# A change to a kernel

A Trainium2 kernel in Tile. Each change is traced through the code before it is run; then its result is given, and at the end why.

## The inputs

From the reference program:

~~~python
D_MODEL = 1024
BATCH = 1
SEQ = 256
DEPTH = 2
D_MIX = D_MODEL
N_ATTN_HEADS = 8
HEAD_DIM = 64
D_ATTN = N_ATTN_HEADS * HEAD_DIM
D_LRU = D_MIX - D_ATTN
N_LRU_BLOCKS = 8
LRU_BLOCK = D_LRU // N_LRU_BLOCKS
CONV_WIDTH = 4
LRU_C = 8.0
DILATED_PATTERNS = ((128, 1), (512, 4), (2048, 16))
N_BUCKETS = 32
MAX_DISTANCE = 2048
D_IN = 3 * D_ATTN + 2 * D_LRU
D_FF_DENSE = 2816
N_EXPERTS = 8
TOP_K = 2
D_FF_EXPERT = 3584
N_DENSE = (DEPTH + 1) // 2
N_MOE = DEPTH // 2
DEEPNORM_ALPHA = (2.0 * DEPTH) ** 0.25
DEEPNORM_BETA = (8.0 * DEPTH) ** -0.25
LN_EPS = 1e-5
RMS_EPS = 1e-6
NEG_INF = -1e30
kernel_name = 'hybrid_rglru_dilated_attn_moe'
f32 = jnp.float32
_drawn_inputs = setup_inputs
def setup_inputs(seed: int = 0) -> dict:
    key = jax.random.key(seed)
    ks = jax.random.split(key, 24)
    nrm = lambda k, shape, scale: jax.random.normal(k, shape, f32) * scale
    a0 = jax.random.uniform(ks[9], (DEPTH, D_LRU), f32, minval=0.9, maxval=0.999)
    s0 = a0 ** (1.0 / LRU_C)
    return {
        'x': nrm(ks[0], (BATCH, SEQ, D_MODEL), 1.0),
        'w_in': nrm(ks[1], (DEPTH, D_MODEL, D_IN), D_MODEL ** -0.5),
        'conv_w': nrm(ks[2], (DEPTH, CONV_WIDTH, 1, D_LRU), CONV_WIDTH ** -0.5),
        'conv_b': nrm(ks[3], (DEPTH, D_LRU), 0.01),
        'w_a': nrm(ks[4], (DEPTH, N_LRU_BLOCKS, LRU_BLOCK, LRU_BLOCK), LRU_BLOCK ** -0.5),
        'b_a': nrm(ks[5], (DEPTH, D_LRU), 0.01),
        'w_x': nrm(ks[6], (DEPTH, N_LRU_BLOCKS, LRU_BLOCK, LRU_BLOCK), LRU_BLOCK ** -0.5),
        'b_x': nrm(ks[7], (DEPTH, D_LRU), 0.01),
        'lru_lambda': jnp.log(s0) - jnp.log1p(-s0),
        'rel_bias': nrm(ks[8], (N_BUCKETS, N_ATTN_HEADS), 0.5),
        'g_attn': 1.0 + nrm(ks[10], (DEPTH, D_ATTN), 0.02),
        'g_lru': 1.0 + nrm(ks[11], (DEPTH, D_LRU), 0.02),
        'w_out': nrm(ks[12], (DEPTH, D_MIX, D_MODEL), D_MIX ** -0.5 * DEEPNORM_BETA),
        'ln1_g': 1.0 + nrm(ks[13], (DEPTH, D_MODEL), 0.02),
        'ln1_b': nrm(ks[14], (DEPTH, D_MODEL), 0.01),
        'ln2_g': 1.0 + nrm(ks[15], (DEPTH, D_MODEL), 0.02),
        'ln2_b': nrm(ks[16], (DEPTH, D_MODEL), 0.01),
        'ffn_w_gate': nrm(ks[17], (N_DENSE, D_MODEL, D_FF_DENSE), D_MODEL ** -0.5),
        'ffn_w_up': nrm(ks[18], (N_DENSE, D_MODEL, D_FF_DENSE), D_MODEL ** -0.5),
        'ffn_w_down': nrm(ks[19], (N_DENSE, D_FF_DENSE, D_MODEL), D_FF_DENSE ** -0.5 * DEEPNORM_BETA),
        'router_w': nrm(ks[20], (N_MOE, D_MODEL, N_EXPERTS), D_MODEL ** -0.5),
        'moe_w_gate': nrm(ks[21], (N_MOE, N_EXPERTS, D_MODEL, D_FF_EXPERT), D_MODEL ** -0.5),
        'moe_w_up': nrm(ks[22], (N_MOE, N_EXPERTS, D_MODEL, D_FF_EXPERT), D_MODEL ** -0.5),
        'moe_w_down': nrm(ks[23], (N_MOE, N_EXPERTS, D_FF_EXPERT, D_MODEL), D_FF_EXPERT ** -0.5 * DEEPNORM_BETA),
    }
def setup_inputs(seed=0):
    import zlib
    import numpy as np
    out = dict(_drawn_inputs(seed))
    spreads = {}
    factors = {'b_a': 22.949, 'b_x': 8.0, 'g_attn': 6.386, 'g_lru': 11.953}
    for name, (base, spread) in spreads.items():
        noise = np.random.default_rng([zlib.crc32(name.encode()), seed]).standard_normal(out[name].shape)
        drawn = base * np.exp(spread * noise) if base else spread * noise
        out[name] = __import__('jax').numpy.asarray(drawn.astype(out[name].dtype))
    for name, factor in factors.items():
        out[name] = (out[name] * factor).astype(out[name].dtype)
    return out
~~~

## The kernel

This version passes the check below. Parts that the changes do not touch are left out, as marked.

~~~python
import math
from contextlib import ExitStack
import concourse.bass as bass
import concourse.tile as tile
from concourse import mybir
from concourse.bass import ds
from concourse._compat import with_exitstack
F32 = mybir.dt.float32
F32R = mybir.dt.float32r
I32 = mybir.dt.int32
AF = mybir.ActivationFunctionType
ALU = mybir.AluOpType
AX = mybir.AxisListType
P = 128
D = 1024
S = 256
H = 8
DA = 512
DIN = 2560
FD = 2816
FE = 3584
E = 8
DEPTH = 2
ALPHA = (2.0 * DEPTH) ** 0.25
LN_EPS = 1e-5
RMS_EPS = 1e-6
GELU_C = math.sqrt(2.0 / math.pi)
KC = D // P
UNSEL = 1024.0
NHI = 4
SLOT = {"wb": 0, "uc": 1, "qT": 2, "kT": 3, "rg": 4, "ig": 5, "av": 6, "th": 7, "gt": 8, "tg": 9,
# ... lines 32 to 37 stand in the diff
class WeightStream:
    def __init__(self, tc, pool, units):
        self.nc = tc.nc
        self.units = units
        self.loaded = 0
        self.n_hi = 0
        self.n_lo = 0
        self.taken = 0
# ... lines 46 to 71 stand in the diff
    def _split_tile(self, i, kind):
        slot = self.ring[kind].pop(0)
        self.ring[kind].append(slot)
        return self._tile(slot, i, kind, F32R)
    def _fill(self):
        while self.free and self.loaded < len(self.units):
# ... lines 78 to 84 stand in the diff
        self.loaded += 1
        if i == 0:
            for j, (a, _) in enumerate(self._parts(i)):
                self.nc.sync.dma_start(w[a], src[a])
# ... lines 89 to 101 stand in the diff
            m = 4 if i == 0 else 2
            return [((slice(None), slice(j * k // m, (j + 1) * k // m)), None) for j in range(m)]
        return [((slice(None),), None)]
    def _hi(self):
        i = self.n_hi
        while self.loaded <= i:
            self._load()
        w = self.w[i]
        hi = self._split_tile(i, "hi")
        for a, sc in self._parts(i):
            if sc is None:
                self.nc.scalar.activation(hi[a], w[a], AF.Copy)
            else:
                self.nc.scalar.activation(hi[a], w[a], AF.Copy, scale=sc)
            if i == 0:
                self.first[1](0)
        self.hl[i] = [hi]
        self.n_hi += 1
    def _lo(self, engine=None):
        i = self.n_lo
# ... lines 122 to 134 stand in the diff
                V.scalar_tensor_tensor(lo[a], w[a], sc, hi[a].bitcast(F32),
                                       op0=ALU.mult, op1=ALU.subtract)
            if i == 0:
# ... lines 138 to 155 stand in the diff
        while self.n_lo <= i:
            self._lo()
        self.taken += 1
        self.ahead(look)
        return self.hl.pop(i)
@with_exitstack
def trunk(ctx, tc, x, xT, w_in, w_out, prm, wbd, rb, ohc, cst, ln1_g, ln1_b, ln2_g, ln2_b,
          ffn_w_gate, ffn_w_up, ffn_w_down, router_w, moe_w_gate, moe_w_up, moe_w_down, out):
    nc = tc.nc
    V, A, T, G = nc.vector, nc.scalar, nc.tensor, nc.gpsimd
    base = ctx.enter_context(tc.tile_pool(name="base", bufs=1))
    ps = ctx.enter_context(tc.tile_pool(name="ps", bufs=1, space=bass.MemoryType.PSUM))
    dram = ctx.enter_context(tc.tile_pool(name="dram", bufs=1, space=bass.MemoryType.DRAM))
    ctx.enter_context(tc.manual_schedule())
    cnt = [0]
    def sm(shape=None):
        cnt[0] += 1
        t = ps.tile([P, 512], F32, name=f"sm{cnt[0]}", tag="sm", bufs=4)
        if shape:
            t = t.rearrange("p (a b) -> p a b", a=shape)
        return t
    bank_pool = [None, None]
    def banks():
        if bank_pool[0] is not None:
            bank_pool[0].close()
        cnt[0] += 1
        bank_pool[0] = ExitStack()
        bank_pool[1] = bank_pool[0].enter_context(
            tc.tile_pool(name=f"banks{cnt[0]}", bufs=1, space=bass.MemoryType.PSUM, reuse_waits="tile"))
    def halves():
        cnt[0] += 1
        return [bank_pool[1].tile([P, 512], F32, name=f"acc{cnt[0]}_{i}", tag="acc", bufs=4) for i in range(2)]
    def big(shape=None):
        cnt[0] += 1
        t = bank_pool[1].tile([P, 1024], F32, name=f"big{cnt[0]}", tag="big", bufs=2)
        if shape:
            t = t.rearrange("p (a b) -> p a b", a=shape)
        return t
    def mm(o, l, r, first, last):
        T.matmul(o, l, r, start=first, stop=last)
    units = []
    TS = [slice(0, P), slice(P, S)]
    HS = [slice(0, 512), slice(512, 1024)]
    def prm_col(L, i, c):
        j = L * 72 + i * 4 + c
        return prms[:, j:j + 1]
    def ln_col(L, which, gb, k):
# ... lines 203 to 209 stand in the diff
        for i, c in enumerate((4, 6, 0, 2)):
# ... lines 211 to 216 stand in the diff
            unit(ffn_w_gate[fp], 8)
            unit(ffn_w_up[fp], 8)
            if fp > 0:
# ... lines 220 to 236 stand in the diff
    mx_stack = ExitStack()
    lnq = mx_stack.enter_context(tc.tile_pool(name="lnq", bufs=1))
    mpool = mx_stack.enter_context(tc.tile_pool(name="mpool", bufs=1))
    prms = lnq.tile([P, 144], F32, name="prms")
    all_units()
    U = WeightStream(tc, wpool, units)
    mxp = ctx.enter_context(tc.tile_pool(name="mxp", bufs=1, side="right"))
    xh = mxp.tile([P, KC, S], F32R, name="xh", tag="xh")
    xl = mxp.tile([P, KC, S], F32R, name="xl", tag="xl")
    ax = mxp.tile([P, 2, D], F32, name="ax", tag="ax")
    csts = base.tile([P, 384], F32, name="csts")
    ident = csts[:, 0:128]
    iota = csts[:, 128:256]
    jmask = csts[:, 256:384].rearrange("p (t a b) -> p t a b", t=2, a=8)
    setup = mpool.tile([P, 1024], F32, name="setup", tag=f"m4_{SLOT['setup']}")
# ... lines 252 to 261 left out
    V.tensor_scalar(onesr, ones[:, 0:1].to_broadcast([P, P]), 1.0, None, op0=ALU.mult)
    bias_t = mxp.tile([P, H, S], F32, name="bias_t", tag="bias_t")
    rw = lnq.tile([P, KC, E], F32, name="rw")
    def row_bcast(v):
        return bass.AP(tensor=v.tensor, offset=v.offset, ap=[[0, P], [1, D]])
    def ln_params(g, b, L):
        tg = lnq.tile([P, D], F32, name=f"lng{cnt[0]}", tag="lng")
        tb = lnq.tile([P, D], F32, name=f"lnb{cnt[0]}", tag="lnb")
        cnt[0] += 1
        nc.sync.dma_start(tg, row_bcast(g[L]))
        nc.sync.dma_start(tb, row_bcast(b[L]))
        return tg, tb
    def rsqrt(o, ms, eps, scale):
        V.tensor_scalar(o, ms, scale, eps, op0=ALU.mult, op1=ALU.add)
        G.tensor_tensor(out=o, in0=o, in1=mhalf, op=ALU.pow)
    class LayerNorm:
        def __init__(self, r, gb, o):
            self.r, self.gb, self.o = r, gb, o
            self.st = lnp.tile([P, 2, 6], F32, name=f"st{cnt[0]}", tag="st", bufs=2)
            self.mv = lnp.tile([P, 2], F32, name=f"mv{cnt[0]}", tag="mv", bufs=2)
            cnt[0] += 1
        def stats(self, hf):
            V.bn_stats(self.st[:, hf, :], self.r[:, HS[hf]])
# ... lines 285 to 300 left out
    def run(mms, between={}):
# ... lines 302 to 305 left out
    xt = [rt.tile([P, D], F32, name=f"xt{t}") for t in range(2)]
# ... lines 307 to 331 left out
        for _ in range(n):
# ... lines 333 to 341 left out
    U.first = (x_load, x_split)
    U.after = {2: bias_loads, 3: small_loads}
# ... lines 344 to 351 left out
        G.tensor_scalar(zv, lam, 1.0, 0.0, op0=ALU.mult, op1=ALU.max)
        G.tensor_tensor(out=ev, in0=ev, in1=zv, op=ALU.add)
        A.activation(ev, ev, AF.Exp, scale=-1.0)
        G.tensor_scalar(zv, ev, 2.0, None, op0=ALU.add)
        V.reciprocal(z2, zv)
        G.tensor_tensor(out=zv, in0=ev, in1=z2, op=ALU.mult)
        G.tensor_tensor(out=z2, in0=zv, in1=zv, op=ALU.mult)
# ... lines 359 to 362 left out
        G.tensor_tensor(out=sr, in0=sr, in1=zv, op=ALU.mult)
        G.tensor_scalar(ev, lam, -1.0, 0.0, op0=ALU.mult, op1=ALU.max)
        G.tensor_scalar(sr, sr, 2.0, None, op0=ALU.mult)
        G.tensor_tensor(out=sr, in0=sr, in1=ev, op=ALU.add)
# ... lines 367 to 375 left out
        G.tensor_tensor(out=rwg, in0=rw, in1=col(0), op=ALU.mult)
        G.tensor_tensor(out=rwt, in0=rw, in1=col(1), op=ALU.mult)
    def router_bias():
        V.tensor_reduce(out=rwb, in_=rwt.rearrange("p k e -> p e k"), op=ALU.add, axis=AX.X)
# ... lines 380 to 395 left out
    def proj_unit(p, w, o):
        wh, wl = w
        for c in range(2):
            cs = slice(c * P, (c + 1) * P)
# ... lines 400 to 410 left out
    def first_projects(prev):
# ... lines 412 to 414 left out
        for t in range(2):
            p = sm(2)
            mms = []
            for j in range(2):
                wh, wl = w[j]
# ... lines 420 to 436 left out
        for hf in range(2):
            mm(acc[hf], lh, wh[:, HS[hf]], first, False)
            mm(acc[hf], lh, wl[:, HS[hf]], False, False)
        for hf in range(2):
            mm(acc[hf], ll, wh[:, HS[hf]], False, last)
    def mixer(L, pool, prev):
# ... lines 443 to 466 left out
        if prev is None:
            banks()
            p = big(2)
            wh, wl = U.next()
            for k in range(KC):
                for c in range(2):
                    cs = slice(c * P, (c + 1) * P)
# ... lines 474 to 498 left out
        for g, (dst, bi) in enumerate(((rg, 5), (ig, 6))):
# ... lines 500 to 512 left out
        V.tensor_tensor(out=rg, in0=av, in1=av, op=ALU.mult)
        V.scalar_tensor_tensor(th, rg, 1.0, th, op0=ALU.add, op1=ALU.mult)
        V.tensor_tensor(out=ig, in0=ig, in1=uc, op=ALU.mult)
        project_to(kT, 1, 1.0)
        A.activation(th, th, AF.Sqrt, scale=-0.25)
        V.tensor_tensor(out=ig, in0=ig, in1=th, op=ALU.mult)
# ... lines 519 to 533 left out
        for par in range(2):
            pr = slice(par * 64, par * 64 + 64)
# ... lines 536 to 563 left out
        V.tensor_scalar(tg, tg, 0.044715, 1.0, op0=ALU.mult, op1=ALU.add)
        V.tensor_tensor(out=tg, in0=tg, in1=gt, op=ALU.mult)
        A.activation(tg, tg, AF.Tanh, scale=GELU_C)
        V.scalar_tensor_tensor(gt, tg, 1.0, gt, op0=ALU.add, op1=ALU.mult)
        V.tensor_tensor(out=gt, in0=gt, in1=uc, op=ALU.mult)
        for kh in range(2):
            wh, wl = U.next(1 - kh)
            for t in range(2):
                for k in range(4):
                    kk = kh * 4 + k
# ... lines 574 to 588 left out
        V.tensor_tensor(out=Ll, in0=gt, in1=Lh.bitcast(F32), op=ALU.subtract)
# ... lines 590 to 601 left out
        G.tensor_tensor(out=tg[:, 0:2], in0=tg[:, 0:2], in1=tg[:, 2:4], op=ALU.add)
        G.tensor_tensor(out=tg[:, 0], in0=tg[:, 0], in1=tg[:, 1], op=ALU.add)
# ... lines 604 to 606 left out
        def out_l(u, mid=None):
            wh, wl = U.next(2)
            for t in range(2):
# ... lines 610 to 614 left out
                for j in range(2):
                    c = 2 * u + j
                    down_mm((p[:, 0, :], p[:, 1, :]), c == 0, c == 3, Lh[:, c, TS[t]], Ll[:, c, TS[t]],
                            wh[:, j, :], wl[:, j, :])
# ... lines 619 to 621 left out
        if L == 0:
            V.tensor_scalar(ax, ax, ALPHA, None, op0=ALU.mult)
        U.ahead(2)
        out_l(0)
        pss = sm()
# ... lines 627 to 630 left out
        U.ahead(4)
# ... lines 632 to 635 left out
        for t in range(2):
            sq = mt([P, DA], f"sq{t}")
            p = sm(8)
            for h in range(H):
                par, c = h % 2, h // 2
                hv = slice(h * 64, (h + 1) * 64)
# ... lines 642 to 645 left out
                    mm(p[:, h, :], PTb[par][:, c, :], vt[:, 1, hv], False, True)
            V.tensor_tensor(out=O[:, t], in0=p, in1=Z[:, t, :, None].to_broadcast([P, H, 64]), op=ALU.mult)
            A.activation(sq, Of[t], AF.Square, accum_out=ra[:, t:t + 1])
            rsqrt(ra[:, t:t + 1], ra[:, t:t + 1], RMS_EPS, 1.0 / DA)
        oT = []
        def o_transposes(t):
            q = sm(4)
            for c in range(4):
                T.transpose(q[:, c, :], Of[t][:, c * P:(c + 1) * P], ident)
            oT.append(q)
        out_l(1, lambda: o_transposes(0))
        o_transposes(1)
        for t in range(2):
            q = oT[t]
# ... lines 660 to 668 stand in the diff
            p = pas[t][hf] = sm()
            n = HS[hf]
            m = []
            for c in range(4):
                wh, wl = wA[c // 2]
                m.append((p, Ah[:, c, TS[t]], wh[:, c % 2, n], c == 0, False))
                m.append((p, Ah[:, c, TS[t]], wl[:, c % 2, n], False, False))
            for c in range(4):
                m.append((p, Al[:, c, TS[t]], wA[c // 2][0][:, c % 2, n], False, c == 3))
            return m
        def add(t, hf, aside=False):
            n = HS[hf]
            if aside:
                q = mt([P, 512], "aside")
                A.activation(q, pas[t][hf], AF.Copy, scale=ra[:, t:t + 1])
                G.tensor_tensor(out=r[t][:, n], in0=r[t][:, n], in1=q, op=ALU.add)
            else:
                V.scalar_tensor_tensor(r[t][:, n], pas[t][hf], ra[:, t:t + 1], r[t][:, n], op0=ALU.mult, op1=ALU.add)
        return mms, add, gb
    def dense(pool, prev):
        nfp = FD // 256
        n_split = [0]
        def split(src):
            hhl = pool.tile([P, 2, 2, S], F32R, name=f"hhl{cnt[0]}", tag=f"m4_{4 + n_split[0] % 4}")
            cnt[0] += 1
            n_split[0] += 1
            A.activation(hhl[:, 0], src, AF.Copy)
            V.tensor_tensor(out=hhl[:, 1], in0=src, in1=hhl[:, 0].bitcast(F32), op=ALU.subtract)
            return hhl
        def glu(pg, pu):
            sg = pool.tile([P, 2, S], F32, name=f"sg{cnt[0]}", tag="m2", bufs=NM2)
            A.activation(sg, pg, AF.Silu)
            V.tensor_tensor(out=sg, in0=sg, in1=pu, op=ALU.mult)
            return split(sg)
        def down(fp, t, w, hhl):
            for j in range(2):
                down_mm(acc[t], fp == 0 and j == 0, fp == nfp - 1 and j == 1,
                        hhl[:, 0, j, TS[t]], hhl[:, 1, j, TS[t]], w[0][:, j, :], w[1][:, j, :])
# ... lines 707 to 709 left out
        acc = [halves(), halves()]
        sg = pool.tile([P, 2, S], F32, name="sgx", tag="m2", bufs=NM2)
        for t in range(2):
            A.activation(sg[:, t, :], px[t][:, 0, :], AF.Silu)
            V.tensor_tensor(out=sg[:, t, :], in0=sg[:, t, :], in1=px[t][:, 1, :], op=ALU.mult)
        for fp in range(1, nfp):
            pg = project()
            if fp == 1:
                hprev = split(transpose_pair(lambda t, c: sg[:, t, c * P:(c + 1) * P]))
            pu = project()
# ... lines 720 to 726 left out
            hprev, hold = hcur, hprev
        U._lo(G)
        w = [U.next(1), U.next(0)]
        hh = [hold, hprev]
# ... lines 731 to 744 left out
        def add(t, hf, aside=False):
            n = HS[hf]
            if aside:
                q = pool.tile([P, 512], F32, name="aside", tag="m2", bufs=NM2)
                A.activation(q, acc[t][hf], AF.Copy)
                G.tensor_tensor(out=ax[:, t, n], in0=ax[:, t, n], in1=q, op=ALU.add)
            else:
                V.tensor_tensor(out=ax[:, t, n], in0=ax[:, t, n], in1=acc[t][hf], op=ALU.add)
# ... lines 753 to 769 left out
        mms, add, gb = f
        ln = [LayerNorm(ax[:, t, :], gb, xt[t]) for t in range(2)]
        for hf in range(2):
# ... lines 773 to 800 left out
    mms, add, gb = f
    ln = [LayerNorm(ax[:, t, :], gb, xt[t]) for t in range(2)]
    def center(t):
        mv = ln[t].mv
        V.bn_aggr(mv, ln[t].st)
        V.tensor_scalar(ax[:, t, HS[0]], ax[:, t, HS[0]], mv[:, 0:1], None, op0=ALU.subtract)
        rsqrt(mv[:, 1:2], mv[:, 1:2], LN_EPS, 1.0)
        V.tensor_scalar(ax[:, t, HS[1]], ax[:, t, HS[1]], mv[:, 0:1], None, op0=ALU.subtract)
    def normalise(t):
        for n in HS:
            V.scalar_tensor_tensor(xt[t][:, n], ax[:, t, n], ln[t].mv[:, 1:2], gb[0][:, n],
                                   op0=ALU.mult, op1=ALU.mult)
            G.tensor_tensor(out=xt[t][:, n], in0=xt[t][:, n], in1=gb[1][:, n], op=ALU.add)
    lg = rt.tile([P, 2, E], F32, name="lg")
    cmp = lnq.tile([P, 2, E, 2, E], F32, name="cmp")
    rank = rt.tile([P, 2, E], F32, name="rank")
    sel = rt.tile([P, 2, E], F32R, name="sel")
    def logits(t):
        p = sm()
        for k in range(KC):
            mm(p[:, 0:E], xf[k // 4][:, k % 4, TS[t]], rwg[:, k, :], k == 0, k == KC - 1)
        return p
    def select(t, p):
        V.scalar_tensor_tensor(lg[:, t, :], p[:, 0:E], ln[t].mv[:, 1:2], rwb, op0=ALU.mult, op1=ALU.add)
        le = lg[:, t, :, None].to_broadcast([P, E, E])
        lj = lg[:, t, None, :].to_broadcast([P, E, E])
        c = cmp[:, t]
        V.tensor_tensor(out=c[:, :, 0, :], in0=lj, in1=le, op=ALU.is_equal)
        V.tensor_tensor(out=c[:, :, 0, :], in0=c[:, :, 0, :], in1=jmask[:, t], op=ALU.mult)
        V.tensor_tensor(out=c[:, :, 1, :], in0=lj, in1=le, op=ALU.is_gt)
        V.tensor_reduce(out=rank[:, t, :], in_=c.rearrange("p e a j -> p e (a j)"), op=ALU.add, axis=AX.X)
        V.tensor_scalar(sel[:, t, :], rank[:, t, :], 1.5, None, op0=ALU.is_lt)
    for hf in range(2):
# ... lines 834 to 836 left out
    center(0)
    run(mms(1, 0))
    add(1, 0)
    ln[1].stats(0)
    normalise(0)
    run(mms(1, 1), {9: lambda: transpose_x(ax[:, 0, :], 0, xf_emit(0))})
    add(1, 1)
    ln[1].stats(1)
    center(1)
    transpose_x(ax[:, 0, :], 1, xf_emit(0))
    plg = logits(0)
    keep_warm(1, big())
    for q in range(2):
        transpose_x(ax[:, 1, :], q, xf_emit(1))
# ... lines 851 to 868 stand in the diff
    zs = rt.tile([P, 2], F32, name="zs")
# ... lines 870 to 903 stand in the diff
    def combine(oht, y, hf, prc):
        for t in range(2):
            p = sm()
            mm(p, oht[:, t, :], y[0], True, False)
            mm(p, oht[:, t, :], y[1], False, True)
# ... lines 909 to 1096 stand in the diff
    ln[1].stats(0)
    last_combine(1, y)
    for t in range(2):
        ln[t].stats(1)
        mv = ln[t].mv
        V.bn_aggr(mv, ln[t].st)
        V.tensor_scalar(nmean[:, t:t + 1], mv[:, 0:1], -1.0, None, op0=ALU.mult)
        rsqrt(mv[:, 1:2], mv[:, 1:2], LN_EPS, 1.0)
        for n in HS:
            A.activation(xt[t][:, n], ax[:, t, n], AF.Identity, bias=nmean[:, t:t + 1])
    for t in range(2):
        for n in HS:
            V.scalar_tensor_tensor(ax[:, t, n], xt[t][:, n], ln[t].mv[:, 1:2], gbt[:, 0, n],
                                   op0=ALU.mult, op1=ALU.mult)
            (G, V)[t].tensor_tensor(out=xt[t][:, n], in0=ax[:, t, n], in1=gbt[:, 1, n], op=ALU.add)
            (nc.sync, nc.scalar)[t].dma_start(out[t * P:(t + 1) * P, n], xt[t][:, n])
    moe_stack.close()
    bank_pool[0].close()
_NAMES = ["x", "xT", "w_in", "w_out", "prm", "wbd", "rb", "ohc", "cst", "ln1_g", "ln1_b", "ln2_g", "ln2_b",
          "ffn_w_gate", "ffn_w_up", "ffn_w_down", "router_w", "moe_w_gate", "moe_w_up", "moe_w_down"]
def _layout(i):
# ... lines 1118 to 1121 left out
    x = a["x"].reshape(S, D)
# ... lines 1123 to 1129 left out
    r["w_in"] = np.stack([np.stack([cblk(w[L], c0, 256) for c0 in (1536, 1792, 0, 256, 512, 768, 2048, 2304)] +
                                   [cblk(w[L, kh * 512:kh * 512 + 512], 1024, 512) for kh in range(2)])
                          for L in range(DEPTH)])
    r["w_out"] = np.stack([np.stack([rblk(w, c * P, 2) for c in (4, 6, 0, 2)]) for w in a["w_out"]])
    for n in ("ffn_w_gate", "ffn_w_up"):
        r[n] = np.ascontiguousarray(a[n][0].reshape(KC, P, -1, 256).transpose(2, 1, 0, 3)).reshape(-1, P, 2048)
    r["ffn_w_down"] = np.ascontiguousarray(a["ffn_w_down"][0].reshape(-1, 2, P, D).transpose(0, 2, 1, 3)) \
        .reshape(-1, P, 2048)
    for n in ("moe_w_gate", "moe_w_up"):
        r[n] = np.ascontiguousarray(a[n][0].reshape(E, 2, 4, P, -1, 512).transpose(0, 4, 1, 3, 2, 5)) \
            .reshape(E, -1, 2, P, 2048)
    r["moe_w_down"] = np.ascontiguousarray(a["moe_w_down"][0].reshape(E, -1, 2, 2, P, D).transpose(0, 1, 2, 4, 3, 5)) \
        .reshape(E, -1, 2, P, 2048)
    r["xT"] = np.ascontiguousarray(x.T.reshape(KC, P, S).transpose(1, 0, 2))
# ... lines 1144 to 1146 left out
    for L in range(DEPTH):
# ... lines 1148 to 1180 left out
def kernel(**inputs):
# ... lines 1182 to 1187 left out
    for name in _NAMES:
        v = data[name]
        arrays[f"in_{name}_dram"] = v
        args.append(nc.dram_tensor(f"in_{name}_dram", v.shape, mybir.dt.from_np(v.dtype), kind="ExternalInput").ap())
    args.append(nc.dram_tensor("out_0_dram", (S, D), F32, kind="ExternalOutput").ap())
# ... lines 1193 to 1196 left out
~~~

## The check

Each version is built for the chip and then run in the instruction-level simulator with its race detector on. The run must end, and the outputs must be finite and agree with the reference within bounds. A version can fail by a data race, a semaphore race, a deadlock, NaN or inf, wrong values, a read of memory that it has not written, or a refusal by the build. The simulator fills memory that was never written with NaN and refuses most reads of bytes that still belong to an earlier tile. Tile gives a tile its slot at its first write; tiles of one tag take their slots in the order in which the code first writes them, while other ready work may be reordered; a deadlock over slots is found when the kernel is built.

## Change 1, to the kernel above

~~~diff
--- before.py
+++ after.py
@@ -32,6 +32,8 @@
         "P10": 10, "P11": 0, "vt": 4, "Lh": 5, "Ll": 6, "PTa0": 7, "PTa1": 3, "O": 10, "Ah": 2, "Al": 1,
         "xT0": 6, "xT1": 7, "setup": 9, "xf0": 0, "xf1": 9}
 NM2 = 3
+SEQ = (None, 3, 0, 4, 1, 5, 2, 6)
+CAP = (128, 64, 128, 64, 128, 64, 64, 64)
 NW_BASE = 5
 NW_EXTRA = 5
 LOOK = 2
@@ -46,26 +48,21 @@
         self.w = {}
         self.hl = {}
         self.owner = {}
+        self.n_split = sum(u[3] for u in units)
         self.free = [(pool, f"w{j}") for j in range(NW_BASE)]
         self.ring = {p: [(pool, f"{p}{j}") for j in range(NHI)] for p in ("hi", "lo")}
         self.first = None
         self.after = {}
         self.lent = None
-        self.held = None
     def add(self, slots):
         self.free += slots
         self._fill()
-    def hold(self):
-        self.held = []
-    def release(self):
-        slots, self.held = self.held, None
-        self.add(slots)
     def lend(self, slot):
         self.lent = slot
         self.add([slot])
-    def shrink(self, kind):
-        self.free.append(self.ring[kind].pop(0))
-        self._fill()
+    def shrink(self, n):
+        for _ in range(n):
+            self.add([self.ring[kind].pop(0) for kind in ("hi", "lo")])
     def _tile(self, slot, i, kind, dt):
         k, n = self.units[i][1]
         return slot[0].tile([P, k, n], dt, name=f"{kind}{i}", tag=slot[1])
@@ -78,7 +75,9 @@
             self._load()
     def _load(self):
         i = self.loaded
-        src, dims, scale = self.units[i]
+        src, dims, scale, split = self.units[i]
+        if not split:
+            src = src()
         self.owner[i] = self.free.pop(0)
         w = self._tile(self.owner[i], i, "w", F32)
         self.w[i] = w
@@ -89,13 +88,13 @@
                 self.first[0](j + 1)
         elif i in (1, len(self.units) - 2, len(self.units) - 1):
             for j, (a, _) in enumerate(self._parts(i)):
-                self.nc.sync.dma_start(w[a], src[a] if i == 1 else src[:, j])
+                self.nc.sync.dma_start(w[a], src[a] if i == 1 else src[:, :, j])
         else:
             self.nc.sync.dma_start(w, src)
         if i in self.after:
             self.after[i]()
     def _parts(self, i):
-        _, (k, n), scale = self.units[i]
+        _, (k, n), scale, _ = self.units[i]
         if scale is not None:
             return [((slice(None), slice(j, j + 1)), scale[j]) for j in range(2)]
         if i < 2 or i >= len(self.units) - 2:
@@ -122,13 +121,10 @@
         while self.n_hi <= i:
             self._hi()
         V = engine or self.nc.vector
-        last = i >= len(self.units) - 2
         w = self.w.pop(i)
         hi = self.hl[i][0]
         lo = self._split_tile(i, "lo")
         for j, (a, sc) in enumerate(self._parts(i)):
-            if last and j == 1:
-                V = self.nc.gpsimd
             if sc is None:
                 V.tensor_tensor(out=lo[a], in0=w[a], in1=hi[a].bitcast(F32), op=ALU.subtract)
             else:
@@ -138,18 +134,27 @@
                 self.first[1](1)
         self.hl[i].append(lo)
         self.n_lo += 1
+        self._freed(i)
+    def _freed(self, i):
         slot = self.owner.pop(i)
         if slot == self.lent:
             self.lent = None
-        elif self.held is not None:
-            self.held.append(slot)
         else:
             self.add([slot])
+    def raw(self):
+        i = self.taken
+        while self.loaded <= i:
+            self._load()
+        self.taken += 1
+        return i, self.w.pop(i)
+    def done(self, *ids):
+        for i in ids:
+            self._freed(i)
     def ahead_hi(self, n=LOOK):
-        while self.n_hi < min(len(self.units), self.taken + n):
+        while self.n_hi < min(self.n_split, self.taken + n):
             self._hi()
     def ahead(self, n=LOOK):
-        while self.n_lo < min(len(self.units), self.taken + n):
+        while self.n_lo < min(self.n_split, self.taken + n):
             self._lo()
     def next(self, look=LOOK):
         i = self.taken
@@ -203,7 +208,7 @@
         j = L * 72 + 40 + which * 16 + gb * 8 + k
         return prms[:, j:j + 1]
     def unit(src, k, scale=None):
-        units.append((src.rearrange("p (k n) -> p k n", k=k), (k, 2048 // k), scale))
+        units.append((src.rearrange("p (k n) -> p k n", k=k), (k, 2048 // k), scale, True))
     def mixer_units(L):
         for i in range(10):
             unit(w_in[L, i], 8 if i < 8 else 4)
@@ -211,6 +216,20 @@
             unit(w_out[L, i], 2, [prm_col(L, 8 + (c + j) // 4, (c + j) % 4) for j in range(2)])
     NB = FE // 512
     blocks = [(e, b) for e in range(E) for b in range(NB)]
+    expert_id = {0: 0}
+    def expert_of(s):
+        if s not in expert_id:
+            expert_id[s] = nc.values_load(
+                idi[0:1, s - 1:s], engines=[mybir.EngineType.SP], min_val=1, max_val=E - 1,
+                skip_runtime_bounds_check_because="the ranks of experts 1 to 7 are a permutation of 0 to 6")
+        return expert_id[s]
+    def moe_unit(w, s, b, half, k):
+        def src():
+            e = expert_of(s)
+            if s == 0:
+                return w[e, b, half].rearrange("p (k n) -> p k n", k=k)
+            return w[ds(e, 1), b, half].rearrange("o p (k n) -> p (o k) n", k=k)
+        units.append((src, (k, 2048 // k), None, False))
     def all_units():
         mixer_units(0)
         for fp in range(FD // 256):
@@ -220,17 +239,18 @@
                 unit(ffn_w_down[fp - 1], 2)
         unit(ffn_w_down[FD // 256 - 1], 2)
         mixer_units(1)
-        for i, (e, b) in enumerate(blocks):
+        for i, (s, b) in enumerate(blocks):
             for w in (moe_w_gate, moe_w_up):
                 for kh in range(2):
-                    unit(w[e, b, kh], 4)
+                    moe_unit(w, s, b, kh, 4)
             if i > 0:
-                e1, b1 = blocks[i - 1]
                 for j in range(2):
-                    unit(moe_w_down[e1, b1, j], 2)
+                    moe_unit(moe_w_down, *blocks[i - 1], j, 2)
         for hf in range(2):
-            src = moe_w_down[E - 1, NB - 1].rearrange("u p (j d) -> p u j d", j=2)[:, :, :, HS[hf]]
-            units.append((src, (4, 512), None))
+            def src(hf=hf):
+                w = moe_w_down[ds(expert_of(E - 1), 1), NB - 1]
+                return w.rearrange("o u p (j d) -> p (o u) j d", j=2)[:, :, :, HS[hf]]
+            units.append((src, (4, 512), None, False))
     wpool = ctx.enter_context(tc.tile_pool(name="wpool", bufs=1))
     lnp = ctx.enter_context(tc.tile_pool(name="lnp", bufs=1))
     rt = ctx.enter_context(tc.tile_pool(name="rt", bufs=1))
@@ -660,9 +680,8 @@
             A.activation(Ah[:, :, TS[t]], q, AF.Copy)
             out_r(t)
             V.tensor_tensor(out=Al[:, :, TS[t]], in0=q, in1=Ah[:, :, TS[t]].bitcast(F32), op=ALU.subtract)
-        if L == DEPTH - 1:
-            U.hold()
-        U._lo(G)
+        if L < DEPTH - 1:
+            U._lo(G)
         wA = [U.next(0), U.next(0)]
         pas = [[None, None], [None, None]]
         def mms(t, hf):
@@ -851,18 +870,15 @@
     keep_warm(2, big())
     normalise(1)
     select(0, plg)
-    U._hi()
     select(1, logits(1))
     keep_warm(7, big())
-    U.ahead_hi(4)
+    U.shrink(NHI)
     mx_stack.close()
     banks()
     ep = moe_stack.enter_context(tc.tile_pool(name="ep", bufs=1, reuse_waits="tile"))
     U.add([(ring_stack.enter_context(tc.tile_pool(name=f"wx{j}", bufs=1, side="right", reuse_waits="tile")), "w")
            for j in range(NW_EXTRA)])
     U.lend((mxp, "ax"))
-    U.release()
-    U._lo(G)
     pr = rt.tile([P, 2, E], F32, name="pr")
     pos = rt.tile([P, 2, E], F32, name="pos")
     mxl = rt.tile([P, 2], F32, name="mxl")
@@ -870,34 +886,50 @@
     nmean = rt.tile([P, 2], F32, name="nmean")
     cntf = rt.tile([P, 1], F32, name="cntf")
     cnti = rt.tile([1, 1], I32, name="cnti")
+    cnt8 = ep.tile([P, E], F32, name="cnt8")
+    cap8 = ep.tile([P, E], F32, name="cap8")
+    rank7 = ep.tile([P, E - 1], F32, name="rank7")
+    cmp7 = ep.tile([P, E - 1, 2, E - 1], F32, name="cmp7")
+    perm = ep.tile([P, E - 1, E - 1], F32, name="perm")
+    tmp7 = ep.tile([P, E - 1, E - 1], F32, name="tmp7")
+    id7 = ep.tile([P, E - 1], F32, name="id7")
+    posq = ep.tile([P, 2, E], F32, name="posq")
+    prq = ep.tile([P, 2, E], F32, name="prq")
+    idi = ep.tile([1, E - 1], I32, name="idi")
     pp = sm()
     mm(pp[:, 0:2 * E], trir, sel.rearrange("p t e -> p (t e)"), True, False)
     mm(pp[:, E:2 * E], onesr, sel[:, 0, :], False, True)
     keep_warm(3, halves()[0])
     V.tensor_copy(pos, pp[:, 0:2 * E].rearrange("p (t e) -> p t e", t=2))
     selv = sel.bitcast(F32)
-    def one_hot(pool, posc, name):
-        oh = pool.tile([P, 2, P], F32, name=name, tag="oh")
+    def one_hot(pool, posc, name, T=P, bufs=1):
+        oh = pool.tile([P, 2, P // T, T], F32, name=name, tag="oh", bufs=bufs)
         for t in range(2):
-            V.tensor_scalar(oh[:, t, :], iota, posc(t), None, op0=ALU.is_equal)
+            V.tensor_scalar(oh[:, t], iota[:, None, 0:T].to_broadcast([P, P // T, T]), posc(t), None,
+                            op0=ALU.is_equal)
         return oh
-    def gather(oh, dst):
-        for q in range(2):
-            p = sm(4)
-            for j in range(4):
-                k = q * 4 + j
+    def gather(oh, dst, T=P):
+        n = 512 // T
+        for q in range(KC // n):
+            p = sm()[:, 0:n * T].rearrange("p (a b) -> p a b", a=n)
+            for j in range(n):
+                k = q * n + j
                 for t in range(2):
-                    mm(p[:, j, :], xt[t][:, k * P:(k + 1) * P], oh[:, t, :], t == 0, t == 1)
-            dst(q, p)
+                    mm(p[:, j, :], xt[t][:, k * P:(k + 1) * P], oh[:, t, 0, :], t == 0, t == 1)
+            dst(slice(q * n, q * n + n), p)
     def transposed_one_hot(pool, oh, name):
         p = sm()
         for t in range(2):
-            T.transpose(p[:, t * P:(t + 1) * P], oh[:, t, :], ident)
+            T.transpose(p[:, t * P:(t + 1) * P], oh[:, t].rearrange("p c n -> p (c n)"), ident)
         oht = pool.tile([P, 2, P], F32R, name=name, tag="oht")
         V.tensor_copy(oht, p[:, 0:2 * P].rearrange("p (t n) -> p t n", t=2))
         return oht
     def y_split(pool, a, name, tags=("y0", "y1")):
-        y = [pool.tile([P, 512], F32R, name=f"{name}{i}", tag=tags[i]) for i in range(2)]
+        if tags is None:
+            y = pool.tile([P, 2, 512], F32R, name=name, tag="g", bufs=2)
+            y = [y[:, i, :] for i in range(2)]
+        else:
+            y = [pool.tile([P, 512], F32R, name=f"{name}{i}", tag=tags[i]) for i in range(2)]
         A.activation(y[0], a, AF.Copy)
         V.tensor_tensor(out=y[1], in0=a, in1=y[0].bitcast(F32), op=ALU.subtract)
         return y
@@ -909,188 +941,209 @@
             V.scalar_tensor_tensor(ax[:, t, HS[hf]], p, prc(t), ax[:, t, HS[hf]], op0=ALU.mult, op1=ALU.add)
     st = {}
     ohe = {}
-    def expert_one_hot(e):
-        ohe[e] = one_hot(ep, lambda t: pos[:, t, e:e + 1], f"oh{e}")
-    def start_expert(e):
-        gh = ep.tile([P, KC, P], F32R, name=f"gh{e}", tag="gh")
-        gl = ep.tile([P, KC, P], F32R, name=f"gl{e}", tag="gl")
-        def dst(q, p):
-            a = slice(q * 4, q * 4 + 4)
-            A.activation(gh[:, a, :], p, AF.Copy)
-            V.tensor_tensor(out=gl[:, a, :], in0=p, in1=gh[:, a, :].bitcast(F32), op=ALU.subtract)
-        gather(ohe[e], dst)
-        st[e] = (gh, gl)
-    def moe_project(gh, gl, between=None, look=LOOK):
-        p = sm()
+    def expert_one_hot(s):
+        ohe[s] = one_hot(ep, lambda t: (pos if s == 0 else posq)[:, t, s:s + 1], f"oh{s}", CAP[s], 2)
+    def start_expert(s):
+        g = ep.tile([P, KC, CAP[s]], F32, name=f"g{s}", tag="g", bufs=2)
+        def dst(a, p):
+            A.activation(g[:, a, :], p, AF.Copy)
+        gather(ohe[s], dst, CAP[s])
+        st[s] = g
+    def moe_project(s, g, between=None):
+        T_ = CAP[s]
+        C = P // T_
+        n = 512 // C
+        p = sm()[:, 0:n]
         for kh in range(2):
-            wh, wl = U.next(look if kh else LOOK)
+            i, w = U.raw()
             if kh == 1 and between is not None:
                 between()
             for k in range(4):
                 kk = kh * 4 + k
-                mm(p, gh[:, kk, :], wh[:, k, :], kk == 0, False)
-                mm(p, gh[:, kk, :], wl[:, k, :], False, False)
-                mm(p, gl[:, kk, :], wh[:, k, :], False, kk == KC - 1)
+                for c in range(C):
+                    mm(p[c * T_:(c + 1) * T_, :], g[:, kk, :], w[:, k, c * n:(c + 1) * n], kk == 0, kk == KC - 1)
+            U.done(i)
         return p
     acc = {}
-    def transpose_block(e, b, h):
+    def transpose_block(s, b, h):
+        nj = 4 * CAP[s] // P
         p = sm(4)
-        for j in range(4):
+        for j in range(nj):
             T.transpose(p[:, j, :], h[:, j * P:(j + 1) * P], ident)
-        if (e, b) == blocks[-1]:
-            hh, hl = [ep.tile([P, KC, P], F32R, name=f"{n}x", tag=n)[:, 0:4, :] for n in ("gh", "gl")]
-        else:
-            hh, hl = [ep.tile([P, 4, P], F32R, name=f"{n}{e}_{b}", tag=n) for n in ("hh", "hl")]
-        A.activation(hh, p, AF.Copy)
-        V.tensor_tensor(out=hl, in0=p, in1=hh.bitcast(F32), op=ALU.subtract)
-        return hh, hl
-    def down_block(e, b, h, hh, hl, between=None):
+        ht = ep.tile([P, nj, P], F32, name=f"ht{s}_{b}", tag="ht")
+        A.activation(ht, p[:, 0:nj, :], AF.Copy)
+        return ht
+    def down_block(s, b, ht):
         if b == 0:
-            acc[e] = halves()
-        a = acc[e]
-        for u in range(2):
-            wh, wl = U.next(LOOK if between is None else 1 - u)
-            if u == 1 and between is not None:
-                U.ahead(1)
-                between()
-            for j in range(2):
-                c = u * 2 + j
-                first = b == 0 and c == 0
-                last = b == NB - 1 and c == 3
-                for hf in range(2):
-                    mm(a[hf], hh[:, c, :], wh[:, j, HS[hf]], first, False)
-                    mm(a[hf], hh[:, c, :], wl[:, j, HS[hf]], False, False)
-                for hf in range(2):
-                    mm(a[hf], hl[:, c, :], wh[:, j, HS[hf]], False, last)
-    def finish_expert(e):
-        oht = transposed_one_hot(ep, ohe[e], f"oht{e}")
+            acc[s] = halves()
+        a = acc[s]
+        T_ = CAP[s]
+        C = P // T_
+        i0, w0 = U.raw()
+        if C == 1:
+            for u in range(2):
+                i, w = (i0, w0) if u == 0 else U.raw()
+                for j in range(2):
+                    c = u * 2 + j
+                    for hf in range(2):
+                        mm(a[hf], ht[:, c, :], w[:, j, HS[hf]], b == 0 and c == 0, b == NB - 1 and c == 3)
+                U.done(i)
+            return
+        i1, w1 = U.raw()
+        for j in range(2):
+            for hf in range(2):
+                for c, w in enumerate((w0, w1)):
+                    r = slice(c * T_, (c + 1) * T_)
+                    mm(a[hf][r], ht[:, j, r], w[:, j, HS[hf]], b == 0 and j == 0, b == NB - 1 and j == 1)
+        U.done(i0, i1)
+    def finish_expert(s):
+        oht = transposed_one_hot(ep, ohe[s], f"oht{s}")
         for hf in range(2):
-            y = y_split(ep, acc[e][hf], f"y{e}_{hf}_")
+            y = y_split(ep, acc[s][hf], f"y{s}_{hf}_")
             yield
-            combine(oht, y, hf, lambda t: pr[:, t, e:e + 1])
+            combine(oht, y, hf, lambda t: prq[:, t, s:s + 1])
     expert_one_hot(0)
     V.tensor_reduce(out=mxl, in_=lg, op=ALU.max, axis=AX.X, negate=True)
     for t in range(2):
         A.activation(pr[:, t, :], lg[:, t, :], AF.Exp, bias=mxl[:, t:t + 1])
     A.activation(zs, mxl, AF.Silu)
-    U.ahead(4)
     start_expert(0)
     def route_weights():
         pc = sm()
         for t in range(2):
             mm(pc[:, 0:E], onesr, sel[:, t, :], t == 0, t == 1)
-        V.tensor_reduce(out=cntf, in_=pc[:, 0:E], op=ALU.max, axis=AX.X)
-        V.tensor_copy(cnti, cntf[0:1, 0:1])
+        V.tensor_copy(cnt8, pc[:, 0:E])
+        n = E - 1
+        le = cnt8[:, 1:E, None].to_broadcast([P, n, n])
+        lj = cnt8[:, None, 1:E].to_broadcast([P, n, n])
+        V.tensor_tensor(out=cmp7[:, :, 0, :], in0=lj, in1=le, op=ALU.is_equal)
+        V.tensor_tensor(out=cmp7[:, :, 0, :], in0=cmp7[:, :, 0, :], in1=jmask[:, 0, 1:E, 1:E], op=ALU.mult)
+        V.tensor_tensor(out=cmp7[:, :, 1, :], in0=lj, in1=le, op=ALU.is_gt)
+        V.tensor_reduce(out=rank7, in_=cmp7.rearrange("p e a j -> p e (a j)"), op=ALU.add, axis=AX.X)
+        for s in range(1, E):
+            V.tensor_scalar(perm[:, s - 1, :], rank7, float(SEQ[s]), None, op0=ALU.is_equal)
+        V.tensor_scalar(id7, iota[:, 1:E], UNSEL, None, op0=ALU.add)
+        V.tensor_tensor(out=tmp7, in0=perm, in1=id7[:, None, :].to_broadcast([P, n, n]), op=ALU.mult)
+        V.tensor_reduce(out=id7, in_=tmp7, op=ALU.add, axis=AX.X)
+        V.tensor_copy(idi, id7[0:1, :])
         V.tensor_tensor(out=pr, in0=pr, in1=selv, op=ALU.mult)
         V.tensor_reduce(out=zs, in_=pr, op=ALU.add, axis=AX.X)
         V.reciprocal(zs, zs)
         V.tensor_tensor(out=pr, in0=pr, in1=zs[:, :, None].to_broadcast([P, 2, E]), op=ALU.mult)
+        for src, dst in ((pos, posq), (pr, prq)):
+            V.tensor_copy(dst[:, :, 0:1], src[:, :, 0:1])
+            for t in range(2):
+                V.tensor_tensor(out=tmp7, in0=perm, in1=src[:, t, None, 1:E].to_broadcast([P, n, n]), op=ALU.mult)
+                V.tensor_reduce(out=dst[:, t, 1:E], in_=tmp7, op=ALU.add, axis=AX.X)
+        V.memset(cap8[:, 0:1], float(CAP[0]))
+        V.tensor_scalar(cap8[:, 1:E], perm[:, 0, :], float(CAP[1]), None, op0=ALU.mult)
+        for s in range(2, E):
+            V.scalar_tensor_tensor(cap8[:, 1:E], perm[:, s - 1, :], float(CAP[s]), cap8[:, 1:E],
+                                   op0=ALU.mult, op1=ALU.add)
+        V.tensor_tensor(out=cnt8, in0=cnt8, in1=cap8, op=ALU.subtract)
+        V.tensor_reduce(out=cntf, in_=cnt8, op=ALU.max, axis=AX.X)
+        V.tensor_scalar(cnti, cntf[0:1, 0:1], 0.0, None, op0=ALU.max)
     pend = None
-    for e, b in blocks:
-        gh, gl = st[e]
-        hhl = []
-        pg = moe_project(gh, gl, None if pend is None else lambda: hhl.extend(transpose_block(*pend)))
-        h = ep.tile([P, 512], F32, name=f"h{e}_{b}", tag="h")
+    for s, b in blocks:
+        g = st[s]
+        hts = []
+        pg = moe_project(s, g, None if pend is None else lambda: hts.append(transpose_block(*pend)))
+        n = 512 * CAP[s] // P
+        h = ep.tile([P, n], F32, name=f"h{s}_{b}", tag="h")
         A.activation(h, pg, AF.Silu)
-        if e == 0 and b == 0:
-            U.shrink("lo")
-        if (e, b) == (0, 0):
-            U.shrink("hi")
-        if e == 1 and b == 0:
+        if (s, b) == (0, 0):
+            route_weights()
+        if s == 1 and b == 0:
             assert U.lent is None
             ax = mxp.tile([P, 2, D], F32, name="axm", tag="ax")
             for t in range(2):
                 scaled(t)
-        if b == 1 and e > 0:
+        if b == 1 and s > 0:
             next(fin)
-        pu = moe_project(gh, gl, look=1 if (e, b) == blocks[-1] else LOOK)
+        pu = moe_project(s, g)
         V.tensor_tensor(out=h, in0=h, in1=pu, op=ALU.mult)
-        if b == NB - 1 and e + 1 < E:
-            start_expert(e + 1)
-            expert_one_hot(e)
+        if b == NB - 1 and s + 1 < E:
+            start_expert(s + 1)
         if pend is not None:
-            tail = []
-            if (e, b) == blocks[-1]:
-                down_block(*pend, *hhl, lambda: tail.extend(transpose_block(e, b, h)))
-            else:
-                down_block(*pend, *hhl)
-            if b == 1 and e > 0:
+            down_block(*pend[0:2], hts[0])
+            if b == 1 and s > 0:
                 next(fin, None)
             if b == 0:
-                fin = finish_expert(e - 1)
+                fin = finish_expert(s - 1)
                 next(fin)
-        if b == 2:
-            if e == 0:
-                route_weights()
-            expert_one_hot(min(e + 1, E - 1))
-        if (e, b) == (E - 1, 3):
+        if b == 2 and s + 1 < E:
+            expert_one_hot(s + 1)
+        if (s, b) == (E - 1, 3):
             oht_last = transposed_one_hot(ep, ohe[E - 1], f"oht{E - 1}")
-        pend = (e, b, h)
+        pend = (s, b, h)
     gbt = wpool.tile([P, 2, D], F32, name="gb2", tag=next(tag for pool, tag in U.free if pool is wpool))
     nc.sync.dma_start(gbt[:, 0, :], row_bcast(ln2_g[1]))
     nc.sync.dma_start(gbt[:, 1, :], row_bcast(ln2_b[1]))
-    hh, hl = tail
-    def last_down(hf, w, cs):
-        for c in cs:
-            mm(acc[E - 1][hf], hh[:, c, :], w[0][:, c, :], False, False)
-            mm(acc[E - 1][hf], hh[:, c, :], w[1][:, c, :], False, False)
-            mm(acc[E - 1][hf], hl[:, c, :], w[0][:, c, :], False, c == 3)
+    ht = transpose_block(*pend)
+    def last_down(hf, w, js):
+        for j in js:
+            for c in range(2):
+                r = slice(c * 64, c * 64 + 64)
+                mm(acc[E - 1][hf][r], ht[:, j, r], w[:, 2 * j + c, :], False, j == 1)
     def last_split(hf):
-        return y_split(ep, acc[E - 1][hf], f"y{E - 1}_{hf}_", (("y0", "y1"), ("hh", "hl"))[hf])
+        return y_split(ep, acc[E - 1][hf], f"y{E - 1}_{hf}_", (("y0", "y1"), None)[hf])
     def last_combine(hf, y):
-        combine(oht_last, y, hf, lambda t: pr[:, t, E - 1:E])
-    last_down(0, U.next(1), range(4))
+        combine(oht_last, y, hf, lambda t: prq[:, t, E - 1:E])
+    last_down(0, U.raw()[1], range(2))
     y = last_split(0)
-    w = U.next(0)
-    last_down(1, w, range(2))
+    w = U.raw()[1]
+    last_down(1, w, range(1))
     last_combine(0, y)
-    last_down(1, w, range(2, 4))
+    last_down(1, w, range(1, 2))
     ring_stack.close()
     mc = nc.values_load(cnti[0:1, 0:1], min_val=0, max_val=S)
-    with tc.If(mc > P):
+    with tc.If(mc > 0):
+        V.tensor_tensor(out=pos, in0=pos, in1=cap8[:, None, :].to_broadcast([P, 2, E]), op=ALU.subtract)
         with tc.For_i(0, E, 1) as e:
-            with tc.tile_pool(name="ov", bufs=1) as ov, tc.tile_pool(name="ow", bufs=2) as ow:
-                pc = ov.tile([P, 2], F32, name="pc")
-                wc = ov.tile([P, 2], F32, name="wc")
-                for src, dst in ((pos, pc), (pr, wc)):
-                    V.tensor_copy(dst[:, :, None], src[:, :, ds(e, 1)])
-                V.tensor_scalar(pc, pc, -float(P), None, op0=ALU.add)
-                oh = one_hot(ov, lambda t: pc[:, t:t + 1], "oho")
-                gx = ov.tile([P, KC, P], F32, name="gx")
-                def dst(q, p):
-                    A.activation(gx[:, q * 4:q * 4 + 4, :], p, AF.Copy)
-                gather(oh, dst)
-                oacc = halves()
-                for b in range(NB):
-                    pgu = []
-                    for w in (moe_w_gate, moe_w_up):
-                        p = sm()
-                        for kh in range(2):
-                            wt = ow.tile([P, 4, 512], F32, name=f"wo{cnt[0]}", tag="wo")
-                            nc.sync.dma_start(wt, w[ds(e, 1), b, kh].rearrange("o p (k f) -> p (o k) f", k=4))
-                            for k in range(4):
-                                kk = kh * 4 + k
-                                mm(p, gx[:, kk, :], wt[:, k, :], kk == 0, kk == KC - 1)
-                        pgu.append(p)
-                    h = ov.tile([P, 512], F32, name=f"ho{b}", tag="ho")
-                    A.activation(h, pgu[0], AF.Silu)
-                    V.tensor_tensor(out=h, in0=h, in1=pgu[1], op=ALU.mult)
-                    p = sm(4)
-                    for j in range(4):
-                        T.transpose(p[:, j, :], h[:, j * P:(j + 1) * P], ident)
-                    hT = ov.tile([P, 4, P], F32, name=f"hT{b}", tag="hT")
-                    A.activation(hT, p, AF.Copy)
-                    for u in range(2):
-                        wt = ow.tile([P, 2, D], F32, name=f"wd{b}_{u}", tag="wo")
-                        nc.sync.dma_start(wt, moe_w_down[ds(e, 1), b, u].rearrange("o p (k d) -> p (o k) d", k=2))
-                        for j in range(2):
-                            c = u * 2 + j
-                            for hf in range(2):
-                                mm(oacc[hf], hT[:, c, :], wt[:, j, hf * 512:(hf + 1) * 512],
-                                   b == 0 and c == 0, b == NB - 1 and c == 3)
-                oht = transposed_one_hot(ov, oh, "ohto")
-                for hf in range(2):
-                    combine(oht, y_split(ov, oacc[hf], f"yo{hf}_"), hf, lambda t: wc[:, t:t + 1])
+            oacc = halves()
+            for rnd in range(2):
+                with tc.tile_pool(name=f"ov{rnd}", bufs=1) as ov, tc.tile_pool(name=f"ow{rnd}", bufs=2) as ow:
+                    pc = ov.tile([P, 2], F32, name=f"pc{rnd}")
+                    wc = ov.tile([P, 2], F32, name=f"wc{rnd}")
+                    for src, dst in ((pos, pc), (pr, wc)):
+                        V.tensor_copy(dst[:, :, None], src[:, :, ds(e, 1)])
+                    if rnd:
+                        V.tensor_scalar(pc, pc, -float(P), None, op0=ALU.add)
+                    oh = one_hot(ov, lambda t: pc[:, t:t + 1], f"oho{rnd}")
+                    gx = ov.tile([P, KC, P], F32, name=f"gx{rnd}")
+                    def dst(a, p):
+                        A.activation(gx[:, a, :], p, AF.Copy)
+                    gather(oh, dst)
+                    for b in range(NB):
+                        pgu = []
+                        for w in (moe_w_gate, moe_w_up):
+                            p = sm()
+                            for kh in range(2):
+                                wt = ow.tile([P, 4, 512], F32, name=f"wo{cnt[0]}", tag="wo")
+                                nc.sync.dma_start(wt, w[ds(e, 1), b, kh].rearrange("o p (k f) -> p (o k) f", k=4))
+                                for k in range(4):
+                                    kk = kh * 4 + k
+                                    mm(p, gx[:, kk, :], wt[:, k, :], kk == 0, kk == KC - 1)
+                            pgu.append(p)
+                        h = ov.tile([P, 512], F32, name=f"ho{rnd}_{b}", tag="ho")
+                        A.activation(h, pgu[0], AF.Silu)
+                        V.tensor_tensor(out=h, in0=h, in1=pgu[1], op=ALU.mult)
+                        p = sm(4)
+                        for j in range(4):
+                            T.transpose(p[:, j, :], h[:, j * P:(j + 1) * P], ident)
+                        hT = ov.tile([P, 4, P], F32, name=f"hT{rnd}_{b}", tag="hT")
+                        A.activation(hT, p, AF.Copy)
+                        for u in range(2):
+                            wt = ow.tile([P, 2, D], F32, name=f"wd{rnd}_{b}_{u}", tag="wo")
+                            nc.sync.dma_start(wt, moe_w_down[ds(e, 1), b, u].rearrange("o p (k d) -> p (o k) d", k=2))
+                            for j in range(2):
+                                c = u * 2 + j
+                                for hf in range(2):
+                                    mm(oacc[hf], hT[:, c, :], wt[:, j, hf * 512:(hf + 1) * 512],
+                                       b == 0 and c == 0, b == NB - 1 and c == 3)
+                    oht = transposed_one_hot(ov, oh, f"ohto{rnd}")
+                    for hf in range(2):
+                        combine(oht, y_split(ov, oacc[hf], f"yo{rnd}_{hf}_"), hf, lambda t: wc[:, t:t + 1])
     ln = [LayerNorm(ax[:, t, :], None, None) for t in range(2)]
     ln[0].stats(0)
     y = last_split(1)
~~~

### Trace

1. Hunks in diff order.
   - `SEQ`, `CAP`: rank and capacity per position.
   - `WeightStream`: `hold`/`release` go, `shrink` hands out both rings, units carry a fourth field and may be callables, and `raw`/`done` are added.
   - Unit list: MoE sources are chosen by a register loaded from `idi`.
   - Mixer: `_lo(G)` only when `L < DEPTH - 1`.
   - Routing: small `ep` tiles.
   - `one_hot`, `gather`, `y_split`: variable width `T`, tag `g`.
   - Expert loop: unsplit F32 matmuls, with outputs at partitions 0:64 and 64:128 when the capacity is 64.
   - `route_weights`: permutation and capacities.
   - Tail: `last_down` by halves. Overflow: two rounds.

2. Does anything still split an MoE unit? `ahead` and `ahead_hi` stop at `n_split`. In layer 1, `out_l(0)` has taken one w_out unit, so after `U.ahead(4)` the remaining three are split. `next` calls `_lo` only while `n_lo <= i`. The old `U._lo(G)` would have reached the first MoE unit there and is now guarded; the removed `_hi()` and `ahead_hi(4)` did the same. Calls inside omitted lines cannot be checked.

3. Are the `hi`/`lo` slots free at `U.shrink(NHI)`? All split units are taken at `wA`, and their last readers are the `run(mms(...))` calls, traced earlier. Each slot holds 2048 × 4 = 8192 bytes, as a `w` tile does. The lists empty after four pops each, and no `_split_tile` follows. Removing `hold` moves no base-slot load here, since no `_lo` or `done` is left between its place and that of `release`; each load waits for its own slot's readers.

4. Is `idi` written before a load reads it? Position 0 puts 7×4 + 6×2 = 40 units ahead of position 1, so the first unit of position 1 is index 40. Slots number 5 base + 3 of `mxp` (`bias_t`, `xh`, `xl`) + 8 ring + 5 extra + 1 lent = 22. `route_weights()` is traced in (0,0) after the four units of `pg` and `pu`'s predecessors: exactly two gate units are done by then, so 24 are loaded. `values_load` for position 1 is therefore traced after `V.tensor_copy(idi, id7[0:1, :])`. SP stalls at most for that write, which needs only `sel` and matmuls not fed by unit 40. No cycle forms.

5. Is the lent slot back in time? The lent unit is index 21 and is freed by `_freed` well before (1,0), where `assert U.lent is None` stands. `axm` is then written by `scaled` before the first combine at (1,1).

6. Are the identities right? `rank7` counts larger experts plus masked ties, a permutation of 0..6 given that `jmask` breaks ties as in `select`. Adding `UNSEL` to `iota[:, 1:E]` fits an iota that starts at -1024, making ids 1..7. Does a selected position also carry -1024? The lines building `trir` and `iota` are omitted, but `iota` is compared directly with `pos` in the passing code, so both share one base. `perm[:, s-1, :]` is one-hot over experts, so products and sums give `id7`, `posq` and `prq` exactly. `id7` is read into `tmp7` before being overwritten. Column 0 is copied.

7. Shapes for a capacity of 64. `gather` has n = 8, one pass, `p` = [128, 8, 64], and `g` = [128, 8, 64]. Each j group closes before the next starts, so a cleared bank bit harms no open group. `moe_project` has C = 2, n = 256: c=0 writes rows 0:64 from columns 0:256, c=1 writes rows 64:128 from columns 256:512.

8. Do the two `start` flags in one bank clear each other? The Trainium skill's PSUM page bounds a `first_mm` clear to the bank and the 32-partition quadrants written. Rows 0:64 are quadrants 0-1 and rows 64:128 are quadrants 2-3, so c=1's start leaves c=0's bits. Both operands span all 128 contraction rows, so these are column tiles and not different row tiles. Start partitions 0 and 64 with 64 columns are legal, matching the TensorE page's rule. The operands are plain F32 on both sides.

9. Down projection. `h` is [128, 256], and `T.transpose` for j=0,1 places feature c·256 + j·128 + p in `ht[p, j, c·64+slot]`. Unit c holds block rows c·256 + j·128 + p. `mm(a[hf][r], ht[:, j, r], w[:, j, HS[hf]])` pairs them correctly. Each half leaves a partial sum; the one-hot repeated [P, 2, 64] transposes to rows c·64+slot, so `combine` adds both partials. With capacity 128 the old arithmetic holds: four c, start at c=0 and stop at c=3.

10. Last units. The load writes `w[:, 0:2]` from `src[:, :, 0]`, then `w[:, 2:4]` from j=1, so the index is 2j+u. `last_down` reads `w[:, 2 * j + c, :]`: agreement. Its start is False, continuing block 5's sum, and stop falls at j==1. For hf=1 the js are 0, then 1. The (1, 2, P, 2048) source merges a size-1 `o` with `u`, giving [P, 2, 512] parts on both sides.

11. Rotations. `oh` bufs=2: oh0, oh1 at (0,2), oh2 at (1,2), after oh0's transpose at (1,0). `g` bufs=2: g(s+1) is written at b=6 into g(s-1)'s slot. The final y pair, 4096 bytes, takes g6's slot. `ht` has one slot: its next write is traced after the previous `down_block`. `h` is overwritten after `between()` transposes the old one, since the transpose precedes the kh=1 matmuls that complete `pg`. `acc[s]` is allocated at (s,1), after `acc[s-1]` finishes its sum; four slots hold two pairs. `oht_last` comes at (7,3), after the last combine of position 6 at (7,1).

12. Does `gbt` find a wpool slot? Everything is loaded by then, and `done` has returned ring and base slots. Only the last two units are live of 21 slots, and `gbt` needs 8192 bytes.

13. Space in `ep`: hh+hl (4096) becomes ht (2048), gh+gl equals two `g`, the second `oh` adds 1024, and the small tiles add roughly 1.1 KB. Growth is nearly nil; the total cannot be formed.

14. Overflow. `cap8` gives expert e its position's capacity, and `cntf` is the greatest excess. Any excess enters the If. `pos - cap8` covers slots cap..cap+127 and, after subtracting 128, up to cap+255, above 256 tokens even for cap 64. Already served slots fall below -1024. Unselected positions stay at or above -256, above the iota's last value -897. Natural expert order is used with `pos`, `pr` and `e`, not the permuted copies. Round 1 restarts `oacc` after `y_split` of round 0 reads it, a tracked hazard. `acc[7][1]`, still live, sits in the other pair.

15. Operands: `V.tensor_scalar(cnti, ...)` converts fp32 to int32 in SBUF, partition 0. The change adds no G work. `values_load` with `engines` and the skip reason rests on a signature not printed. Seven SP values are a small register demand.

16. No fault was found. The riskiest new access is the SP read of `idi`, closed by index 40 against 24 loaded units when `route_weights()` is traced. Next are the half-bank accumulations, closed by the quadrant-wise clear. The remaining doubt is unseen builder rules for the register-indexed loads and the space total. The forecast is a pass.

Verdict before the run: it passes the check (chance of passing: 77 in 100).

### Result

The version passed the check. It also gave the right result on a Trainium2 chip.

## Why change 1 passed

A near version deadlocked:

~~~text
DeadlockException: Deadlock detected!
Tile acc364_0_7616 (needed by I-7568, BassTileConditionalBlock from kernel.py::1100) is waiting for a slot of tag 'acc' of pool 'banks133' (bufs=4); only 1 of that tag's slots is held (by acc340_1_7221), but this control-flow block can't start until as many are free as its body uses.
If the tiles on a line above must be live at the same time, raise bufs= for their tag or give some of them another tag.
  line 1246, in kernel: with tile.TileContext(nc) as tc:
~~~

From that version to this one:

~~~diff
--- before.py
+++ after.py
@@ -1101,4 +1101,5 @@
         V.tensor_tensor(out=pos, in0=pos, in1=cap8[:, None, :].to_broadcast([P, 2, E]), op=ALU.subtract)
         with tc.For_i(0, E, 1) as e:
+            oacc = halves()
             for rnd in range(2):
                 with tc.tile_pool(name=f"ov{rnd}", bufs=1) as ov, tc.tile_pool(name=f"ow{rnd}", bufs=2) as ow:
@@ -1114,5 +1115,4 @@
                         A.activation(gx[:, a, :], p, AF.Copy)
                     gather(oh, dst)
-                    oacc = halves()
                     for b in range(NB):
                         pgu = []
~~~

The easiest place to break was the number of `acc` accumulator slots in the overflow block. `halves()` makes two tiles of tag `acc` with `bufs=4`. When `tc.If(mc > 0)` is reached, `last_split(0)` has already read the first half of `acc[E - 1]`. `y = last_split(1)` comes after the block, so the second half is still held: the message names `acc340_1_7221`. That leaves three slots free.

The message gives the rule: a control-flow block cannot start until as many slots are free as its body uses. The near version called `oacc = halves()` inside `for rnd in range(2)`. Python unrolls that loop, so the body made four `acc` tiles against three free slots. The holder's reader stands after the block, and `tc.manual_schedule()` keeps that order here, so the fourth slot could never come free first.

This version calls `halves()` once, above the round loop. The body then needs two slots. Both rounds reuse the pair: round 1's first matmuls restart it with `b == 0 and c == 0`, after round 0's `y_split` has read it. The build needs this whatever the value of `mc`, since it found the deadlock with no program run.

The trace in hindsight. The forecast was right, but the deciding count was never made. Step 14 came nearest: it noted that `acc[7][1]` is "still live" and "in the other pair", but did not set the body's two tiles against three free slots. Step 16 then ranked the `idi` read and the half-bank sums as riskiest.

Step 4 is false in "after the four units of `pg`": `pg` takes two units, kh 0 and 1. Its 22 slots, 24 loaded units and index 40 all recount correctly.

The passing build settles the doubts over `values_load` in step 15 and over space in step 13. Steps 2 and 6 rested partly on omitted lines. The chip result agrees with step 8's quadrant rule; whether the overflow branch ran there is not shown.

To carry over. When an unrolled loop is put inside a Tile `If` or `For_i` body and a tile of some tag is held across the block, count every tile of that tag that the body makes and compare it with `bufs` minus the tiles whose last reader stands after the block.
